# Column-halved final down projection: last-layer PE units, DVE residual adds and output stores

A Trainium2 kernel in raw Bass, reviewed for correctness before it was run.

## The reference

~~~python
import math
import jax, jax.numpy as jnp
from jax import lax
import numpy as np
D_MODEL = 1024
BATCH = 1
SEQ = 512
DEPTH = 2
DA_HEADS = 4
DA_QK = 64
DA_V = 2 * DA_QK
DA_WIDTH = DA_HEADS * DA_V
ROPE_DIM = DA_QK // 4
ROPE_THETA = 500000.0
Q_BLOCK = 128
SC_WIDTH = 256
SC_CONV = 3
S5_WIDTH = 256
S5_GROUP = 16
S5_GROUPS = S5_WIDTH // S5_GROUP
S5_STATE = 64
M2_HEADS = 4
M2_HEAD_DIM = 64
M2_WIDTH = M2_HEADS * M2_HEAD_DIM
M2_GROUPS = 2
M2_STATE = 128
M2_CONV = 4
M2_CHUNK = 128
M2_XBC = M2_WIDTH + 2 * M2_GROUPS * M2_STATE
D_MIX = DA_WIDTH + SC_WIDTH + S5_WIDTH + M2_WIDTH
OFF_Q = 0
OFF_K = OFF_Q + DA_WIDTH
OFF_V = OFF_K + DA_WIDTH
OFF_SC = OFF_V + DA_WIDTH
OFF_S5 = OFF_SC + 3 * SC_WIDTH
OFF_M2Z = OFF_S5 + S5_WIDTH
OFF_M2XBC = OFF_M2Z + M2_WIDTH
OFF_M2DT = OFF_M2XBC + M2_XBC
D_PROJ = OFF_M2DT + M2_HEADS
D_FF = 2816
FFN_CONV = 3
EPS = 1e-6
kernel_name = "hybrid_parallel_heads_diffattn_shortconv_s5_ssd"
def rmsnorm(x, g):
    xf = x.astype(jnp.float32)
    y = xf * lax.rsqrt(jnp.mean(xf * xf, axis=-1, keepdims=True) + EPS)
    return (y * g.astype(jnp.float32)).astype(x.dtype)
def causal_dwconv(x, w):
    k_w, ch = w.shape
    return lax.conv_general_dilated(
        x, w[:, None, :].astype(x.dtype), window_strides=(1,), padding=[(k_w - 1, 0)],
        dimension_numbers=('NWC', 'WIO', 'NWC'), feature_group_count=ch)
def rope_tables(seq):
    inv = 1.0 / (ROPE_THETA ** (jnp.arange(0, ROPE_DIM, 2, dtype=jnp.float32) / ROPE_DIM))
    ang = jnp.arange(seq, dtype=jnp.float32)[:, None] * inv[None, :]
    return jnp.cos(ang), jnp.sin(ang)
def partial_rope(x, cos, sin):
    xr = x[..., :ROPE_DIM].astype(jnp.float32)
    half = ROPE_DIM // 2
    x1, x2 = xr[..., :half], xr[..., half:]
    c = cos[:, None, None, :]
    s = sin[:, None, None, :]
    rot = jnp.concatenate([x1 * c - x2 * s, x1 * s + x2 * c], axis=-1).astype(x.dtype)
    return jnp.concatenate([rot, x[..., ROPE_DIM:]], axis=-1)
def diff_attention(q, k, v, lam, lambda_init, sub_g):
    bsz, seq, nh, _, d = q.shape
    nb = seq // Q_BLOCK
    scale = d ** -0.5
    qb = q.reshape(bsz, nb, Q_BLOCK, nh, 2, d).transpose(1, 0, 2, 3, 4, 5)
    kpos = jnp.arange(seq)
    def block(args):
        qi, i = args
        s = jnp.einsum('bqhcd,bkhcd->bhcqk', qi, k).astype(jnp.float32) * scale
        qpos = i * Q_BLOCK + jnp.arange(Q_BLOCK)
        s = jnp.where(kpos[None, :] <= qpos[:, None], s, -jnp.inf)
        p = jax.nn.softmax(s, axis=-1)
        a = p[:, :, 0] - lam * p[:, :, 1]
        return jnp.einsum('bhqk,bkhe->bqhe', a.astype(v.dtype), v)
    o = lax.map(block, (qb, jnp.arange(nb)))
    o = o.transpose(1, 0, 2, 3, 4).reshape(bsz, seq, nh, 2 * d)
    o = rmsnorm(o, sub_g) * (1.0 - lambda_init)
    return o.reshape(bsz, seq, nh * 2 * d)
def s5_mixer(u, lam_re, lam_im, log_dt, b_re, b_im, c_re, c_im, d_skip, w_glu, b_glu):
    bsz, seq, _ = u.shape
    f32 = jnp.float32
    uf = u.astype(f32).reshape(bsz, seq, S5_GROUPS, S5_GROUP)
    lam = lax.complex(lam_re.astype(f32), lam_im.astype(f32))
    dt = jnp.exp(log_dt.astype(f32))[:, None]
    lam_bar = jnp.exp(lam * dt)
    b = lax.complex(b_re.astype(f32), b_im.astype(f32))
    b_bar = ((lam_bar - 1.0) / lam)[..., None] * b
    bu = jnp.einsum('bsgh,gph->bsgp', uf.astype(jnp.complex64), b_bar)
    a = jnp.broadcast_to(lam_bar, bu.shape)
    def comb(e1, e2):
        a1, x1 = e1
        a2, x2 = e2
        return a2 * a1, a2 * x1 + x2
    _, xs = lax.associative_scan(comb, (a, bu), axis=1)
    c = lax.complex(c_re.astype(f32), c_im.astype(f32))
    y = jnp.einsum('bsgp,ghp->bsgh', xs, c).real \
        + d_skip.astype(f32).reshape(S5_GROUPS, S5_GROUP) * uf
    y = y.reshape(bsz, seq, S5_WIDTH)
    g = jax.nn.gelu(y)
    out = g * jax.nn.sigmoid(g @ w_glu.astype(f32) + b_glu.astype(f32))
    return out.astype(u.dtype)
def segsum(a):
    cs = jnp.cumsum(a, axis=-1)
    seg = cs[..., :, None] - cs[..., None, :]
    n = a.shape[-1]
    return jnp.where(jnp.tril(jnp.ones((n, n), dtype=bool)), seg, -jnp.inf)
def ssd_chunked(x, a, b, c):
    bsz, seq, nh, hp = x.shape
    ns = b.shape[-1]
    nc = seq // M2_CHUNK
    x = x.reshape(bsz, nc, M2_CHUNK, nh, hp)
    b = b.reshape(bsz, nc, M2_CHUNK, nh, ns)
    c = c.reshape(bsz, nc, M2_CHUNK, nh, ns)
    a = a.reshape(bsz, nc, M2_CHUNK, nh).transpose(0, 3, 1, 2)
    a_cs = jnp.cumsum(a, axis=-1)
    decay = jnp.exp(segsum(a))
    scores = jnp.einsum('bclhn,bcshn->bhcls', c, b) * decay
    y_diag = jnp.einsum('bhcls,bcshp->bclhp', scores, x)
    decay_states = jnp.exp(a_cs[..., -1:] - a_cs)
    states = jnp.einsum('bclhn,bhcl,bclhp->bchpn', b, decay_states, x)
    chunk_decay = jnp.exp(a_cs[..., -1])
    def step(h, inp):
        st, dec = inp
        return dec[..., None, None] * h + st, h
    h0 = jnp.zeros((bsz, nh, hp, ns), jnp.float32)
    _, h_in = lax.scan(step, h0, (states.transpose(1, 0, 2, 3, 4), chunk_decay.transpose(2, 0, 1)))
    h_in = h_in.transpose(1, 0, 2, 3, 4)
    y_off = jnp.einsum('bclhn,bchpn,bhcl->bclhp', c, h_in, jnp.exp(a_cs))
    return (y_diag + y_off).reshape(bsz, seq, nh, hp)
def mamba2_mixer(z, xbc, dt_raw, conv_w, conv_b, dt_bias, a_log, d_skip, norm_g):
    bsz, seq, _ = z.shape
    f32 = jnp.float32
    xbc = jax.nn.silu((causal_dwconv(xbc, conv_w) + conv_b.astype(xbc.dtype)).astype(f32))
    xs = xbc[..., :M2_WIDTH].reshape(bsz, seq, M2_HEADS, M2_HEAD_DIM)
    bm = xbc[..., M2_WIDTH:M2_WIDTH + M2_GROUPS * M2_STATE].reshape(bsz, seq, M2_GROUPS, M2_STATE)
    cm = xbc[..., M2_WIDTH + M2_GROUPS * M2_STATE:].reshape(bsz, seq, M2_GROUPS, M2_STATE)
    rep = M2_HEADS // M2_GROUPS
    bm = jnp.repeat(bm, rep, axis=2)
    cm = jnp.repeat(cm, rep, axis=2)
    dt = jax.nn.softplus(dt_raw.astype(f32) + dt_bias.astype(f32))
    a = -jnp.exp(a_log.astype(f32))
    y = ssd_chunked(xs * dt[..., None], a * dt, bm, cm)
    y = y + d_skip.astype(f32)[:, None] * xs
    y = y.reshape(bsz, seq, M2_WIDTH)
    y = rmsnorm(y * jax.nn.silu(z.astype(f32)), norm_g)
    return y.astype(z.dtype)
def setup_inputs(seed: int = 0) -> dict:
    key = jax.random.key(seed)
    ks = iter(jax.random.split(key, 48))
    f32 = jnp.float32
    def nrm(shape, scale):
        return jax.random.normal(next(ks), shape, f32) * scale
    L = DEPTH
    n = jnp.arange(S5_STATE, dtype=f32)
    m2_dt = jnp.exp(jax.random.uniform(next(ks), (L, M2_HEADS), f32, math.log(1e-3), math.log(1e-1)))
    return {
        "x": nrm((BATCH, SEQ, D_MODEL), 1.0),
        "ln1_g": 1.0 + nrm((L, D_MODEL), 0.02),
        "w_in": nrm((L, D_MODEL, D_PROJ), D_MODEL ** -0.5),
        "qk_norm_g": 1.0 + nrm((L, 2, DA_QK), 0.02),
        "da_lambda": nrm((L, 4, DA_QK), 0.1),
        "subln_g": 1.0 + nrm((L, DA_V), 0.02),
        "sc_conv_w": nrm((L, SC_CONV, SC_WIDTH), SC_CONV ** -0.5),
        "s5_lam_re": -0.5 + nrm((L, S5_GROUPS, S5_STATE), 0.01),
        "s5_lam_im": math.pi * n + nrm((L, S5_GROUPS, S5_STATE), 0.01),
        "s5_log_dt": jax.random.uniform(next(ks), (L, S5_GROUPS), f32, math.log(1e-3), math.log(1e-1)),
        "s5_b_re": nrm((L, S5_GROUPS, S5_STATE, S5_GROUP), (2 * S5_GROUP) ** -0.5),
        "s5_b_im": nrm((L, S5_GROUPS, S5_STATE, S5_GROUP), (2 * S5_GROUP) ** -0.5),
        "s5_c_re": nrm((L, S5_GROUPS, S5_GROUP, S5_STATE), (2 * S5_STATE) ** -0.5),
        "s5_c_im": nrm((L, S5_GROUPS, S5_GROUP, S5_STATE), (2 * S5_STATE) ** -0.5),
        "s5_d": nrm((L, S5_WIDTH), 1.0),
        "s5_w_glu": nrm((L, S5_WIDTH, S5_WIDTH), S5_WIDTH ** -0.5),
        "s5_b_glu": nrm((L, S5_WIDTH), 0.01),
        "m2_conv_w": nrm((L, M2_CONV, M2_XBC), M2_CONV ** -0.5),
        "m2_conv_b": nrm((L, M2_XBC), 0.01),
        "m2_dt_bias": m2_dt + jnp.log(-jnp.expm1(-m2_dt)),
        "m2_a_log": jnp.log(jax.random.uniform(next(ks), (L, M2_HEADS), f32, 1.0, 16.0)),
        "m2_d": 1.0 + nrm((L, M2_HEADS), 0.1),
        "m2_norm_g": 1.0 + nrm((L, M2_WIDTH), 0.02),
        "w_out": nrm((L, D_MIX, D_MODEL), D_MIX ** -0.5),
        "ln2_g": 1.0 + nrm((L, D_MODEL), 0.02),
        "ffn_w_gate": nrm((L, D_MODEL, D_FF), D_MODEL ** -0.5),
        "ffn_w_up": nrm((L, D_MODEL, D_FF), D_MODEL ** -0.5),
        "ffn_conv_w": nrm((L, FFN_CONV, D_FF), FFN_CONV ** -0.5),
        "ffn_w_down": nrm((L, D_FF, D_MODEL), D_FF ** -0.5),
    }
def reference(x, ln1_g, w_in, qk_norm_g, da_lambda, subln_g, sc_conv_w,
              s5_lam_re, s5_lam_im, s5_log_dt, s5_b_re, s5_b_im, s5_c_re, s5_c_im,
              s5_d, s5_w_glu, s5_b_glu, m2_conv_w, m2_conv_b, m2_dt_bias, m2_a_log,
              m2_d, m2_norm_g, w_out, ln2_g, ffn_w_gate, ffn_w_up, ffn_conv_w, ffn_w_down):
    bsz, seq, _ = x.shape
    cos, sin = rope_tables(seq)
    for l in range(DEPTH):
        h = rmsnorm(x, ln1_g[l])
        proj = h @ w_in[l]
        q = proj[..., OFF_Q:OFF_K].reshape(bsz, seq, DA_HEADS, 2, DA_QK)
        k = proj[..., OFF_K:OFF_V].reshape(bsz, seq, DA_HEADS, 2, DA_QK)
        v = proj[..., OFF_V:OFF_SC].reshape(bsz, seq, DA_HEADS, DA_V)
        q = partial_rope(rmsnorm(q, qk_norm_g[l, 0]), cos, sin)
        k = partial_rope(rmsnorm(k, qk_norm_g[l, 1]), cos, sin)
        lam_p = da_lambda[l].astype(jnp.float32)
        lambda_init = 0.8 - 0.6 * math.exp(-0.3 * l)
        lam = jnp.exp(jnp.sum(lam_p[0] * lam_p[1])) - jnp.exp(jnp.sum(lam_p[2] * lam_p[3])) + lambda_init
        o_a = diff_attention(q, k, v, lam, lambda_init, subln_g[l])
        sc_b = proj[..., OFF_SC:OFF_SC + SC_WIDTH]
        sc_c = proj[..., OFF_SC + SC_WIDTH:OFF_SC + 2 * SC_WIDTH]
        sc_h = proj[..., OFF_SC + 2 * SC_WIDTH:OFF_S5]
        o_b = sc_b * causal_dwconv(sc_c * sc_h, sc_conv_w[l])
        o_c = s5_mixer(proj[..., OFF_S5:OFF_M2Z], s5_lam_re[l], s5_lam_im[l], s5_log_dt[l],
                       s5_b_re[l], s5_b_im[l], s5_c_re[l], s5_c_im[l], s5_d[l],
                       s5_w_glu[l], s5_b_glu[l])
        o_d = mamba2_mixer(proj[..., OFF_M2Z:OFF_M2XBC], proj[..., OFF_M2XBC:OFF_M2DT],
                           proj[..., OFF_M2DT:D_PROJ], m2_conv_w[l], m2_conv_b[l],
                           m2_dt_bias[l], m2_a_log[l], m2_d[l], m2_norm_g[l])
        mixed = jnp.concatenate([o_a.astype(x.dtype), o_b.astype(x.dtype),
                                 o_c.astype(x.dtype), o_d.astype(x.dtype)], axis=-1)
        x = x + mixed @ w_out[l]
        h2 = rmsnorm(x, ln2_g[l])
        g = causal_dwconv(h2 @ ffn_w_gate[l], ffn_conv_w[l])
        x = x + (jax.nn.silu(g) * (h2 @ ffn_w_up[l])) @ ffn_w_down[l]
    return x
_drawn_inputs = setup_inputs
def setup_inputs(seed=0):
    import zlib
    import numpy as np
    out = dict(_drawn_inputs(seed))
    spreads = {}
    factors = {'qk_norm_g': 3.908,
     'subln_g': 4.395,
     's5_lam_re': 64.0,
     's5_lam_im': 40.824,
     's5_log_dt': 43.856,
     's5_b_re': 56.184,
     's5_b_im': 57.08,
     's5_c_re': 56.608,
     's5_c_im': 57.816,
     's5_b_glu': 64.0,
     'm2_conv_b': 8.0,
     'm2_d': 6.594,
     'm2_norm_g': 5.089,
     'ln2_g': 3.127}
    for name, (base, spread) in spreads.items():
        noise = np.random.default_rng([zlib.crc32(name.encode()), seed]).standard_normal(out[name].shape)
        drawn = base * np.exp(spread * noise) if base else spread * noise
        out[name] = __import__('jax').numpy.asarray(drawn.astype(out[name].dtype))
    for name, factor in factors.items():
        out[name] = (out[name] * factor).astype(out[name].dtype)
    return out
~~~

## The kernel before

This version passed the check below.

Parts that the change does not touch are left out, as marked.

~~~python
from contextlib import ExitStack
import numpy as np
import concourse.bass as bass
from concourse import mybir
F32 = mybir.dt.float32
F32R = mybir.dt.float32r
BF16 = mybir.dt.bfloat16
ALU = mybir.AluOpType
ACT = mybir.ActivationFunctionType
AX = mybir.AxisListType.X
L = 2
D, T, P = 1024, 512, 128
KD = D // P
NQ = T // P
HEADS, QK = 4, 64
ROPE = 16
ROT0, ROT1 = QK - ROPE, QK + ROPE
THETA = 500000.0
SJ, SH = 8, 32
M2H, M2P = 4, 64
FF, FHALF = 22, 11
MIXC, MIXA, MIXB, MIXD = 0, 2, 6, 8
MIXED = 10
KLATE, KEARLY = MIXB, MIXED - MIXB
STEPS = HEADS * NQ
CH, NC = 4, T // 4
BLOCKS = 3
GROUPS = -(-2 * SJ // BLOCKS)
BESIDE = [1, 5, 7, 9, 13, STEPS - 1]
GATES = 3
V_BANK = [0, 1, 6, 7]
HEAD_BANK = [0, 0, 2, 6]
WHOLE_MEAN = 5
EPS = 1e-6
NIN = 28
FINE, COARSE = 32, 16
NT = FINE + COARSE
NEG = -1e30
INV2PI = float(np.float32(1 / (2 * np.pi)))
ROUND = float(1.5 * 2**23)
# ... lines 41 to 43 left out
PI_CAP = 3.1415925
CONSTS, _o = {}, 0
for _name, _n in [("ident", P), ("ones", P), ("tri", P), ("block", P), ("cap", P), ("pick", 4)]:
    CONSTS[_name] = slice(_o, _o + _n)
    _o += _n
NCONST = _o
# ... lines 50 to 55 left out
NPAR = _o
PRE, _o = {}, 0
for _name, _n in [("dal", 4 * QK), ("linit", 1), ("mask", P)]:
    PRE[_name] = slice(_o, _o + _n)
    _o += _n
NPRE = _o
RATES = L * SJ
def build(nc, A):
    with ExitStack() as ctx:
        arena_end = [0]
        def sb(name, shape, dt=F32, at=None):
            size = int(np.prod(shape[1:])) * (2 if dt == BF16 else 4)
            size = -(-size // 32) * 32
            off = arena_end[0] if at is None else at
            if at is None:
                arena_end[0] += size
            offsets[name] = off
            return nc.alloc_sbuf_tensor_at(name, list(shape), dt, offset=base + off)
        def sem(name):
            return ctx.enter_context(nc.semaphore(name))
# ... lines 76 to 94 left out
        G = sb("G", [P, 6, T])
# ... lines 96 to 110 left out
        m2buf = [(G[:, 1], G[:, 2]), (G[:, 3], ex[0][:, :])]
        pre_end = [offsets["ml"] + MIXB * T * 4]
        def early(name, shape, dt=F32):
            t = sb(name, shape, dt, at=pre_end[0])
# ... lines 115 to 118 left out
        lam2 = early("lam2", [P, L, 2])
        assert pre_end[0] <= offsets["ml"] + MIXD * T * 4
        pre_end[0] = offsets["ml"] + MIXD * T * 4
        ones0 = early("ones_first", [P, P])
        phases = []
# ... lines 124 to 135 left out
        cf = sb("cf", [P, 2, SJ, SH])
        local = [sb(f"s5_local{i}", [P, 4, P], at=offsets["mh"] + (4 + i) * T * 4) for i in range(2)]
        rho_powers = sb("rho_powers", [P, SJ, CH + 1])
        powers = sb("powers", [P, 2, SJ, CH + 1])
# ... lines 140 to 146 left out
        partner1 = sb("partner", [P, T], at=offsets["hst"])
        partner = (G[:, 5, :], partner1[:, :])
        par_all = sb("par_all", [P, L, NPAR])
        cst = sb("cst", [P, NCONST])
        rotary = sb("rotary", [P, 2, T])
        cbf = sb("cbf", [P, 2, P], BF16)
        block_r = sb("block_r", [P, P], F32R)
        s16 = sb("s16", [P, 12, NQ * M2H])
        mlam_all = sb("mlam_all", [P, L])
        token_rms = sb("token_rms", [P, NQ])
        soft = sb("soft", [P, 2, 8])
        assert arena_end[0] <= arena_bytes, (arena_end[0], arena_bytes)
        bank = [ctx.enter_context(nc.psum_tensor(f"bank{b}", [P, T], F32)) for b in range(8)]
        ident, ones, tri, block1, cap = [
            cst[:, CONSTS[k]] for k in ("ident", "ones", "tri", "block", "cap")]
        pick = cst[:, CONSTS["pick"]]
        cosT, sinT = rotary[:, 0, :], rotary[:, 1, :]
        eps = eps_all[:, :]
        adt = s16[:, 3, :]
        dve_bank = [sem(f"dve_bank{b}") for b in range(8)]
        act_bank = [sem(f"act_bank{b}") for b in range(8)]
        dve_free = [sem(f"dve_free{b}") for b in range(8)]
        act_free = [sem(f"act_free{b}") for b in range(8)]
        unit_done, unit_out, resid = sem("unit_done"), sem("unit_out"), sem("resid")
        raw_full = [sem(f"raw_full{p}") for p in range(2)]
        wh_full, wh_free, wl_full = sem("wh_full"), sem("wh_free"), sem("wl_full")
        x_loaded = [sem(f"x_loaded{k}") for k in range(KD)]
        rates_loaded, lam_go, lam_exp, mask_ready = [sem(n) for n in ("rates_loaded", "lam_go", "lam_exp", "mask_ready")]
        ones_ready, sq_summed = sem("ones_ready"), sem("sq_summed")
        pre_loaded, par_loaded, cst_loaded, late_loaded = [
            sem(n) for n in ("pre_loaded", "par_loaded", "cst_loaded", "late_loaded")]
        mats_full, out_done = sem("mats_full"), sem("out_done")
        dve_own, pool_own = sem("dve_own"), sem("pool_own")
        par_ready, setup_exp, setup_exp_done, phase_ready, phase_sin = [
            sem(n) for n in ("par_ready", "setup_exp", "setup_exp_done", "phase_ready", "phase_sin")]
        xh_full, sq_full, sq_free, xk_ready, rms_ready = [
            sem(n) for n in ("xh_full", "sq_full", "sq_free", "xk_ready", "rms_ready")]
        wdt_ready, dt_ready, dt_abs, dt_exp, adt_ready = [
            sem(n) for n in ("wdt_ready", "dt_ready", "dt_abs", "dt_exp", "adt_ready")]
        conv_out, xbc_silu, decay_go, decay_exp, z_silu = [
            sem(n) for n in ("conv_out", "xbc_silu", "decay_go", "decay_exp", "z_silu")]
        xbt_ready, logs_ready, m2_exp, mix_ready, mix_read = [
            sem(n) for n in ("xbt_ready", "logs_ready", "m2_exp", "mix_ready", "mix_read")]
        yz_ready, m2sq_ready, m2_rms = sem("yz_ready"), sem("m2sq_ready"), sem("m2_rms")
        tab_full, cf_ready, s5_scanned = sem("tab_full"), sem("cf_ready"), sem("s5_scanned")
        powered_ready, states_ready, b_copied, kernels_copied, local_copied, y_copied = [
            sem(n) for n in ("powered_ready", "states_ready", "b_copied", "kernels_copied", "local_copied", "y_copied")]
        chunked = [sem(f"u_chunked{i}") for i in range(2)]
        y_back = [sem(f"y_back{i}") for i in range(2)]
# ... lines 196 to 206 left out
        head_copied, osq_ready, head_ln, onorm_done = [
            sem(n) for n in ("head_copied", "osq_ready", "head_ln", "onorm_done")]
        g_ready, g_silu, h_ready, h_high, hid_ready = [
            sem(n) for n in ("g_ready", "g_silu", "h_ready", "h_high", "hid_ready")]
        def counter():
            at = {}
# ... lines 213 to 224 left out
        def unit_out_of(l, s):
            return l * (NIN - NQ + 4 * FHALF) + s + 1
        def par_of(l, name, i=0, n=1):
            return par_all[:, l, PARAMS[name][0] + i:PARAMS[name][0] + i + n]
        G_FIRST, G_IN, G_OE, G_OL, G_GU, G_DN = (A["w_first"], KD * P), (A["w_in"], KD * P), \
            (A["w_oe"], KEARLY * P), (A["w_ol"], KLATE * P), \
            (A["w_gu"], KD * P), (A["w_dn"], FHALF * P)
        UNITS = []
        for _l in range(L):
            UNITS += [(G_FIRST, _l, i) for i in range(2)] + [(G_IN, _l, i) for i in range(NIN - 2)]
            UNITS += [(G_OE, _l, i) for i in range(8)] + [(G_OL, _l, i) for i in range(8)]
            for _h in range(2):
                UNITS += [(G_GU, _l, _h * 2 * FHALF + i) for i in range(2 * FHALF)]
                UNITS += [(G_DN, _l, _h * 8 + i) for i in range(8)]
        COLS = [group[1] for group, _, _ in UNITS]
        def unit_bank(s):
            return s % 4 if 2 <= s <= 9 else s % 2
        blk = ctx.enter_context(nc.Block())
        @blk.sync
        def _(sp):
            def weights(g):
                (src, cols), l, i = UNITS[g]
                if g >= 2:
                    sp.wait_ge(wl_full, g - 1)
                s = g % (len(UNITS) // L) - 4
                if 16 <= s < 24:
                    sp.wait_ge(unit_out, unit_out_of(g // (len(UNITS) // L), s))
                    for to, of in ((0, 1), (1, 0)):
                        sp.dma_start(partner[s % 2][ROT0 + to:ROT1:2, :],
                                     G[ROT0 + of:ROT1:2, s % 2, :]).then_inc(partner_in[s % 2], 16)
                sp.dma_start(raw[:, g % 2, 0:cols], src[l, i]).then_inc(raw_full[g % 2], 16)
            sp.dma_start(rates[:, :], A["rates"]).then_inc(rates_loaded, 16)
            sp.dma_start(par_all[:, :, :], A["par"]).then_inc(par_loaded, 16)
            for i in range(KD):
                sp.dma_start(x[:, i, :], A["x"][:, i, :]).then_inc(x_loaded[i], 16)
                if i == 0:
                    weights(0)
            weights(1)
            sp.dma_start(cst[:, :], A["cst"]).then_inc(cst_loaded, 16)
            sp.dma_start(pre[:, :, :], A["pre"]).then_inc(pre_loaded, 16)
            for g in range(2, len(UNITS)):
                weights(g)
                l, s = divmod(g, len(UNITS) // L)
                if s == 2:
                    if l:
                        sp.wait_ge(glu_full, 2 * l)
                    sp.dma_start(bmat[:, :, :, :], A["bmat"][l]).then_inc(mats_full, 16)
                    sp.dma_start(wglu[:, :, :], A["wglu"][l]).then_inc(mats_full, 16)
                if g == 2:
                    sp.dma_start(rotary[:, :, :], A["rotary"]).then_inc(late_loaded, 16)
                    sp.dma_start(cmat[:, :, :, :], A["cmat"]).then_inc(late_loaded, 16)
                if 11 <= s <= 14:
                    i = (s - 11) // 2
                    if s % 2:
                        sp.wait_ge(unit_out, unit_out_of(l, 8 + i))
                    for r in range(2 * (s - 11) % 4, 2 * (s - 11) % 4 + 2):
                        for j in range(4):
                            sp.dma_start(u_chunks[SH * r:SH * r + SH, 4 * i + j, :],
                                         u[SH * j:SH * j + SH, i, (CH - 1 - r) * NC:(CH - r) * NC]).then_inc(chunked[i], 16)
                if s in (20, 21, 26, 27):
                    i = (s - 20) // 6
                    if s in (20, 26):
                        sp.wait_ge(y_copied, 2 * l + i + 1)
                    for t in range(2 * ((s - 20) % 6), 2 * ((s - 20) % 6) + 2):
                        for j in range(4):
                            sp.dma_start(y_turned[SH * j:SH * j + SH, i, t * NC:(t + 1) * NC],
                                         y_chunk[i][SH * t:SH * t + SH, j * NC:(j + 1) * NC]).then_inc(y_back[i], 16)
            for i in range(KD):
                sp.wait_ge(resid, L * 4 * KD - KD + i + 1)
                sp.dma_start(A["out"][:, i, :], x[:, i, :]).then_inc(out_done, 16)
            sp.wait_ge(out_done, 16 * KD)
        @blk.gpsimd
        def _(pool):
            nth = counter()
            own, owned = chain(pool_own)
            tt = nc.gpsimd.tensor_tensor
            unit = iter(range(len(UNITS)))
            temp_free = []
            def low():
                g = next(unit)
                p, cols = g % 2, COLS[g]
                pool.wait_ge(wh_full, g + 1)
                if g >= 2:
                    pool.wait_ge(unit_done, g - 1)
                tt(wl[:, p, 0:cols], raw[:, p, 0:cols], wh[:, p, 0:cols].bitcast(F32),
                   ALU.subtract).then_inc(wl_full, 1)
            def after(i):
                own(i)
                pool.wait_ge(pool_own, owned())
            def table(l, i, c):
                if i == c == 0:
                    pool.wait_ge(unit_out, unit_out_of(l, 0))
                shape, js = [P, 4, COARSE, FINE // CH], slice(4 * i, 4 * i + 4)
                coarse = [rot[:, l, k, js, FINE:NT].unsqueeze(3).broadcast_to(shape) for k in range(2)]
                fine = [rot[:, l, k, js, 0:FINE:CH].unsqueeze(2).broadcast_to(shape) for k in range(2)]
                out, t = [k[:, :].rearrange("p (j a b) -> p j a b", j=4, a=COARSE) for k in (tab[i][c], s5t)]
                own(tt(out, coarse[c], fine[0], ALU.mult))
                after(tt(t, coarse[1 - c], fine[1], ALU.mult))
                w = tt(tab[i][c][:, :], tab[i][c][:, :], s5t[:, :], ALU.add if c else ALU.subtract)
                if c:
                    w.then_inc(tab_full, 1)
                    pool.wait_ge(tab_full, 2 * l + i + 1)
                else:
                    after(w)
            def power_terms(l, n):
# ... lines 330 to 333 left out
                if n % 3 == 2:
                    tt(powered[:, c], powered[:, c], product[:], ALU.add if c else ALU.subtract).then_inc(powered_ready, 1)
                    pool.wait_ge(powered_ready, 2 * l + c + 1)
                    return
# ... lines 338 to 340 left out
            def state_terms(l, n):
                shape, c = [P, SJ, CH, SH], n // 3
                if n % 3 == 2:
                    tt(c_state[c][:], c_state[c][:], product[:], ALU.subtract if c else ALU.add).then_inc(states_ready, 1)
                    pool.wait_ge(states_ready, 2 * l + c + 1)
                    return
# ... lines 347 to 376 left out
            for l in range(L):
                low()
                for s in range(NIN - 1):
# ... lines 380 to 401 left out
                    if s in (15, 21):
                        s5_imaginary(l, (s - 15) // 6)
                for _ in range(16 + 2 * (2 * FHALF + 8)):
                    low()
        @blk.tensor
        def _(pe):
# ... lines 408 to 410 left out
            free_at = {}
            number = iter(range(len(UNITS)))
            def claim(b, freed, k=1):
                if b in free_at:
                    pe.wait_ge(*free_at[b])
                if freed is xbc_silu:
                    raised(unit_out)
                free_at[b] = (freed, raised(freed, k))
            def unit(b, K, hi, lo, out, ready=None, within=None, each=None):
                g = next(number)
                p = g % 2
                assert b % 2 == p
                pe.wait_ge(wh_full, g + 1)
                claim(b, out)
                parts = [range(K)] if ready is None else [range(K - 1), [K - 1]]
                for part, ks in enumerate(parts):
                    for k in ks:
                        if ready is not None:
                            if each is not None:
                                each(k)
                            pe.wait_ge(ready, nth(ready))
                        mm(bank[b][:, :], wh[:, p, k * P:(k + 1) * P], lo[:, k, :], start=(k == 0), stop=False)
                        if ready is not None:
                            w = mm(bank[b][:, :], wh[:, p, k * P:(k + 1) * P], hi[:, k, :], start=False, stop=False)
                    if ready is None:
                        for k in ks:
                            w = mm(bank[b][:, :], wh[:, p, k * P:(k + 1) * P], hi[:, k, :], start=False, stop=False)
                    if ks[-1] == K - 1:
                        w.then_inc(wh_free, 1)
                    if within is not None:
                        within()
                    if part == 0:
                        pe.wait_ge(wl_full, g + 1)
                    for k in ks:
                        w = mm(bank[b][:, :], wl[:, p, k * P:(k + 1) * P], hi[:, k, :], start=False, stop=(k == K - 1))
                w.then_inc(unit_done, 1)
            def units(n, K, hi, lo, out, ready=None):
                for i in range(n):
                    unit(i % 2, K, hi, lo, out, ready if i == 0 else None)
            def first_square(k):
                if k == 0:
                    pe.wait_ge(ones_ready, 1)
                    claim(7, act_free[7])
                pe.wait_ge(sq_full, nth(sq_full))
                w = mm(bank[7][:, :], ones0[:, :], G[:, k % 2, :], start=(k == 0), stop=(k == KD - 1))
                w.then_inc(*((sq_summed, 1) if k < KD - 1 else (act_bank[7], 1)))
            def rms_sum():
                nth(sq_full, KD)
                pe.wait_ge(sq_free, nth(sq_free, KD))
                claim(7, act_free[7])
                mm(bank[7][:, :], ones, ssum[:, :], start=True, stop=True).then_inc(act_bank[7], 1)
            def dt_rows():
                pe.wait_ge(wdt_ready, nth(wdt_ready))
                claim(5, dve_free[5])
                for k in range(KD):
                    r = SH * (k % 4)
                    w = mm(bank[5][r:r + SH, :], wdt[:, k, :], x[:, k, :], start=(k < 4), stop=(k >= 4))
                w.then_inc(dve_bank[5], 1)
            def dt_turn():
                pe.wait_ge(dve_free[5], raised(dve_free[5], 0))
                claim(5, dve_free[5])
                for t in range(NQ):
                    w = mm(bank[5][:, t * M2H:(t + 1) * M2H], G[:, 5, t * P:(t + 1) * P], pick, start=True, stop=True)
                w.then_inc(dve_bank[5], 1)
            def s5_inputs(l, n):
                pe.wait_ge(powered_ready, 2 * l + (1 if n < 2 else 2))
                claim(6, b_copied)
                for k in range(BLOCKS * n, min(BLOCKS * (n + 1), 2 * SJ)):
                    at = (k % BLOCKS) * P
# ... lines 480 to 482 left out
            def s5_kernels(l):
                pe.wait_ge(cf_ready, nth(cf_ready))
                claim(6, kernels_copied)
                for i in range(2):
                    for c in range(2):
# ... lines 488 to 491 left out
            def s5_windows(l, i):
                pe.wait_ge(kernels_copied, l + 1)
                claim(6, local_copied)
                by_time = bank[6][:, :].rearrange("p (j t o) -> p t j o", j=4, t=CH)
                for t in range(CH):
                    w = nc.tensor.transpose(by_time[:, t], kernels[:, i, t:t + CH, :].rearrange("p a b -> p (a b)"), ident)
                w.then_inc(act_bank[6], 1)
            def s5_in(l, i):
                pe.wait_ge(b_copied, GROUPS * (l + 1))
                pe.wait_ge(chunked[i], 16 * 16 * (l + 1))
                claim(2, s5x_ready)
                claim(3, dve_free[3])
                for c in range(2):
                    for j in range(4):
# ... lines 506 to 584 left out
            def qk_mean(l, t):
# ... lines 586 to 594 left out
                mm(bank[4][:, :], block_r[:, :], sq_high[:, :], start=True, stop=False)
                mm(bank[4][:, :], block_r[:, :], sq_low[:, :], start=False, stop=True).then_inc(act_bank[4], 1)
            def v_unit(l, j):
                g = next(number)
                p = g % 2
                pe.wait_ge(wh_full, g + 1)
                passes = ((xl, wh), (xh, wh), (xh, wl))
                for part, (x_part, w_part) in enumerate(passes):
                    if part == 2:
                        pe.wait_ge(wl_full, g + 1)
                    for t in (2, 3, 0, 1):
                        if j == part == 0:
# ... lines 607 to 613 left out
                    if part == 1:
                        w.then_inc(wh_free, 1)
                    if part == 2:
                        w.then_inc(unit_done, 1)
            def token_norm():
                claim(4, token_ready)
# ... lines 620 to 622 left out
            def scores(n):
# ... lines 624 to 635 left out
                for b in banks:
                    mm(bank[b][:, last], cbf[:, 0, :], cbf[:, 1, :], start=False, stop=True).then_inc(dve_bank[b], 1)
            def turn(n):
                pe.wait_ge(probs_ready, nth(probs_ready))
# ... lines 640 to 660 left out
            for l in range(L):
# ... lines 662 to 731 left out
                for n in range(STEPS):
                    if n + 2 < STEPS:
                        scores(n + 2)
                    if n == BESIDE[-1]:
                        unit(1, KEARLY, early_hi, early_lo, resid)
                    turn(n)
                    if n == GATES:
                        s5_glu()
                    if n == BESIDE[0]:
                        pe.wait_ge(mixed_ready, nth(mixed_ready, KEARLY))
                    if n in BESIDE[:-1]:
                        unit(BESIDE.index(n) % 2, KEARLY, early_hi, early_lo, resid)
                    if n == 1:
                        pe.wait_ge(v_ready, HEADS * (l + 1))
                    if n:
                        attend(l, n - 1)
                    if n > NQ and n % NQ == 2:
                        head_sum(HEAD_BANK[n // NQ - 1])
                attend(l, STEPS - 1)
                unit(0, KEARLY, early_hi, early_lo, resid)
                head_sum(HEAD_BANK[HEADS - 1])
                unit(1, KEARLY, early_hi, early_lo, resid)
                units(8, KLATE, mh, ml, resid, mixed_ready)
                unit(0, KD, xh, xl, unit_out, xk_ready)
                rms_sum()
                unit(1, KD, xh, xl, unit_out)
                units(2 * FHALF - 2, KD, xh, xl, unit_out)
                units(8, FHALF, mh, ml, resid, hid_ready)
                units(2 * FHALF, KD, xh, xl, unit_out)
                units(8, FHALF, mh, ml, resid, hid_ready)
        @blk.scalar
        def _(act):
            fn = nc.scalar.activation
            nth = counter()
            unit = iter(range(len(UNITS)))
            normed = iter(range(KD * (2 * L)))
            def flat(ap):
                return ap.rearrange("p a b -> p (a b)")
            def prep(n=1):
                for _ in range(n):
                    g = next(unit)
                    p, cols = g % 2, COLS[g]
                    act.wait_ge(raw_full[p], 16 * (g // 2 + 1))
                    if g >= 2:
                        act.wait_ge(wh_free, g - 1)
                    fn(wh[:, p, 0:cols], raw[:, p, 0:cols], ACT.Copy).then_inc(wh_full, 1)
            def norm_tile(l, k, gain, arrived=None):
                n, p = next(normed), k % 2
                if arrived is None:
                    act.wait_ge(resid, nth(resid))
                else:
                    act.wait_ge(arrived[k], 16)
                fn(xh[:, k, :], x[:, k, :], ACT.Copy, scale=par_of(l, gain, k)).then_inc(xh_full, 1)
                if arrived is None:
# ... lines 786 to 790 left out
            logged = counter()
            def rsqrt_mean(out, b, n, done):
                fn(out, bank[b][:, :], ACT.Ln, scale=1.0 / n, bias=eps).then_inc(act_free[b], 1)
                act.wait_ge(act_free[b], logged(act_free[b]))
                fn(out, out, ACT.Exp, scale=-0.5).then_inc(done, 1)
            def ln_exp_tables():
                nc.scalar.preload_act_table_set("natural_log_exp_and_others")
# ... lines 798 to 801 left out
            def emit(tile, buf):
                act.wait_ge(em_full, nth(em_full))
                fn(mh[:, tile, :], buf, ACT.Copy).then_inc(em_high, 1)
            ln_exp_tables()
            act.wait_ge(setup_exp, 1)
# ... lines 807 to 817 left out
            for l in range(L):
# ... lines 819 to 837 left out
                def s5_copy(i):
                    for k, (out, b) in enumerate(((sD, 2), (sB, 3))):
# ... lines 840 to 842 left out
                        fn(out[:, :], bank[b][:, :], ACT.Copy).then_inc(s5w_ready, 1)
                def s5_weights(out, cols, done):
                    act.wait_ge(act_bank[6], nth(act_bank[6]))
                    fn(out, cols, ACT.Copy).then_inc(done, 1)
                def s5_inputs(n):
                    cols = min(BLOCKS, 2 * SJ - BLOCKS * n) * P
# ... lines 849 to 855 left out
                def v_copy(t):
                    if t == 1:
                        act.wait_ge(unit_done, l * (len(UNITS) // L) + NIN)
                    else:
                        act.wait_ge(act_bank[V_BANK[t]], nth(act_bank[V_BANK[t]]))
# ... lines 861 to 982 left out
                def ffn_tile(i, first):
# ... lines 984 to 988 left out
                    act.wait_ge(h_ready, nth(h_ready))
                    fn(mh[:, i, :], G[:, 3, :], ACT.Copy).then_inc(h_high, 1)
                for half in range(2):
                    for i in range(FHALF):
# ... lines 993 to 995 left out
                    if half == 0:
                        prep(KD)
                nth(resid, KD)
                if l + 1 < L:
                    for k in range(KD):
                        norm_tile(l + 1, k, "g1")
                        prep()
                else:
                    prep(KD - 2)
        @blk.vector
        def _(dve):
# ... lines 1007 to 1010 left out
            MUL, ADD, SUB = ALU.mult, ALU.add, ALU.subtract
# ... lines 1012 to 1028 left out
            def scaled(out, b, order="p t -> p t", **sizes):
                dve.wait_ge(unit_done, nth(unit_done))
                tt(out, bank[b][:, :].rearrange(order, **sizes), rbc[:, :].rearrange(order, **sizes), MUL).then_inc(unit_out, 1)
                return outs(unit_out)
            def taps(out, p, weights, bias=None):
                n = len(weights)
                if bias is None:
                    after(ts(out, pad[:, p, 4:4 + T], weights[n - 1], None, MUL))
                else:
                    after(ts(out, pad[:, p, 4:4 + T], weights[n - 1], bias, MUL, ADD))
                for k in range(1, n - 1):
                    after(stt(out, pad[:, p, 4 - k:4 - k + T], weights[n - 1 - k], out, MUL, ADD))
                return stt(out, pad[:, p, 5 - n:5 - n + T], weights[0], out, MUL, ADD)
            def taps_in_bank(b, p, weights, bias):
                n, out = len(weights), bank[b][:, :]
                after(ts(out, pad[:, p, 4:4 + T], weights[n - 1], bias, MUL, ADD))
                for k in range(1, n - 1):
                    after(stt(out, pad[:, p, 4 - k:4 - k + T], weights[n - 1 - k], out, MUL, ADD))
                stt(out, pad[:, p, 5 - n:5 - n + T], weights[0], out, MUL, ADD).then_inc(conv_out, 1)
            def emit_low(tile, buf):
                dve.wait_ge(em_high, nth(em_high))
                tt(ml[:, tile, :], buf, mh[:, tile, :].bitcast(F32), SUB).then_inc(mixed_ready, 1)
            def residual(o, p):
                dve.wait_ge(unit_done, nth(unit_done))
                tt(x[:, o, :], x[:, o, :], bank[p][:, :], ADD).then_inc(resid, 1)
            def finish_x(l, gain):
                after(nc.vector.memset(ssum[:, :], 0.0))
                residual(0, 0)
                for k in range(KD - 1):
                    residual(k + 1, 1 - k % 2)
                    norm_tile(l, k, gain, sums(sq_free))
                norm_tile(l, KD - 1, gain, sums(sq_free))
            def parameters(l):
                w = par_of(l, "wdt", 0, KD * M2H).rearrange("p (k h) -> p k h", k=KD)
                after(nc.vector.memset(wdt[:, :, :], 0.0))
                gain = par_of(l, "g1", 0, KD).unsqueeze(2).broadcast_to([P, KD, M2H])
                ts(par_of(l, "subg"), par_of(l, "subg"), par_of(l, "oneml"), None, MUL)
                ts(par_of(l, "partg"), par_of(l, "partg"), QK ** -0.5, None, MUL)
                after(ts(par_of(l, "qkg"), par_of(l, "qkg"), QK ** -0.5, None, MUL))
                tt(wdt[:, :, 0:M2H], w, gain, MUL).then_inc(wdt_ready, 1)
            def dt_scaled():
                dve.wait_ge(dve_bank[5], nth(dve_bank[5]))
                tt(G[:, 5, :], bank[5][:, :], rbc[:, :], MUL).then_inc(dve_free[5], 1)
                freed(dve_free[5])
            def small(i):
                return bank[5][:, 32 + 16 * i:48 + 16 * i]
            def m2_dt(l):
                a, e, raw_dt = s16[:, 0, :], s16[:, 1, :], small(0)
                by_head = [P, NQ, M2H]
                dve.wait_ge(dve_bank[5], nth(dve_bank[5]))
# ... lines 1079 to 1110 left out
            def s5_angles():
# ... lines 1112 to 1126 left out
                own(tt(flat(thl), flat(th), thh[:, :].bitcast(F32), SUB))
            def s5_phases(l, part):
                ph, kk, lo = [flat(t[:]) for t in phases[l]]
                shape, js = [P, SJ, NT], slice(l * SJ, (l + 1) * SJ)
# ... lines 1131 to 1157 left out
            def s5_values(l):
# ... lines 1159 to 1163 left out
                N, M, A_, B_, C_, D_ = [t[:, l] for t in (nre, nim, a, b, c, d)]
# ... lines 1165 to 1183 left out
            def lambdas():
                dve.wait_ge(pre_loaded, 16)
                copy(cbf[:, 1, :], pre[:, 0, PRE["mask"]]).then_inc(mask_ready, 1)
                for l in range(L):
                    dal = pre[:, l, PRE["dal"]].rearrange("p (a b c) -> p a b c", a=2, b=2)
                    after(tt(lprod[:, :, :], dal[:, :, 0, :], dal[:, :, 1, :], MUL))
                    w = nc.vector.tensor_reduce(lam2[:, l, :], lprod[:, :, :], AX, ADD)
                    after(w) if l + 1 < L else w.then_inc(lam_go, 1)
            def lambda_factors():
                dve.wait_ge(late_loaded, 32)
# ... lines 1194 to 1196 left out
            a5, c5, e5 = [t[:, :] for t in (sA, sE, sE)]
            def s5_rotate(l, j, part):
                cs, sn = [t[:, :] for t in tab[j]]
                re, im = bank[2][:, :], bank[3][:, :]
# ... lines 1201 to 1343 left out
            def ffn_tile(l, half, i):
# ... lines 1345 to 1352 left out
                dve.wait_ge(h_high, nth(h_high))
                tt(ml[:, i, :], G[:, 3, :], mh[:, i, :].bitcast(F32), SUB).then_inc(hid_ready, 1)
            own(nc.vector.memset(pad[:, :, :], 0.0))
            dve.wait_ge(rates_loaded, 16)
# ... lines 1357 to 1367 left out
            for l in range(L):
# ... lines 1369 to 1372 left out
                for s in range(2, NIN):
# ... lines 1374 to 1451 left out
                    if s >= NIN - NQ:
                        nth(unit_done)
                    if 17 <= s <= 18:
                        s5_rotate(l, 1, s - 17)
# ... lines 1456 to 1464 left out
                for n in range(STEPS):
                    if n - 1 in BESIDE:
                        residual(BESIDE.index(n - 1), BESIDE.index(n - 1) % 2)
                    if n + 1 < STEPS:
                        combine(l, n + 1)
# ... lines 1470 to 1486 left out
                emit_low(MIXA + HEADS - 2, ssum[:, :])
                residual(KD - 3, 1)
                head_out(l, HEADS - 1)
                residual(KD - 2, 0)
                head_emit(l, HEADS - 1)
                emit_low(MIXA + HEADS - 1, ssum[:, :])
                residual(KD - 1, 1)
                dve.wait_ge(mixed_ready, MIXED * (l + 1))
                finish_x(l, "g2")
                dve.wait_ge(rms_ready, 2 * l + 2)
                for i in range(FHALF):
                    ffn_tile(l, 0, i)
                    if l + 1 < L:
                        if 1 <= i <= 5:
                            for part in range(2 * i - 2, min(2 * i, 9)):
                                s5_phases(l + 1, part)
                        if i == 8:
                            s5_values(l + 1)
                for o in range(KD):
                    residual(o, o % 2)
                for i in range(FHALF):
                    ffn_tile(l, 1, i)
                if l + 1 < L:
                    parameters(l + 1)
                    finish_x(l + 1, "g1")
                else:
                    for o in range(KD):
                        residual(o, o % 2)
PAIRS = [d for i in range(ROPE // 2) for d in (i, i + ROPE // 2)]
PLAIN = list(range(ROPE, QK))
QK_ROWS = [(0, d) for d in PLAIN + PAIRS] + [(1, d) for d in PAIRS + PLAIN]
def constants():
    c = np.zeros((P, NCONST), np.float32)
    r = np.arange(P)
    c[:, CONSTS["ident"]] = np.eye(P)
    c[:, CONSTS["ones"]] = 1
    c[:, CONSTS["tri"]] = r[:, None] <= r[None, :]
    cos, sin = np.ones((P, T)), np.zeros((P, T))
    inv = (1.0 / (THETA ** (np.arange(0, ROPE, 2, dtype=np.float32) / ROPE))).astype(np.float32)
    ang = np.arange(T, dtype=np.float32)[:, None] * inv[None, :]
    half = ROPE // 2
    for row, (_, dim) in enumerate(QK_ROWS):
        if dim < ROPE:
            cos[row] = np.cos(ang[:, dim % half])
            sin[row] = np.sin(ang[:, dim % half]) * (-1 if dim < half else 1)
    c[:, CONSTS["block"]] = r[:, None] // QK == r[None, :] // QK
    c[:, CONSTS["pick"]] = r[:, None] % SH == np.arange(M2H)[None, :]
    c[:, CONSTS["cap"]] = np.where(r[None, :] >= r[:, None], 0.0, NEG)
    return c, np.stack([cos, sin], axis=1).astype(np.float32)
def layout(inp):
    def units(w, first_k=0, K=None):
        K = w.shape[1] // P if K is None else K
# ... lines 1539 to 1548 left out
    w_v = w[:, :, b:c].reshape(L, NQ, 2, P, T).transpose(0, 1, 3, 2, 4).reshape(L, NQ, P, KD * P)
    w_in = np.concatenate([units(np.concatenate(order, axis=2)), w_v], axis=1)
    w_first = np.ascontiguousarray(w_in[:, :2])
    gu = np.stack([units(inp["ffn_w_gate"]), units(inp["ffn_w_up"])], axis=2).reshape(L, 2 * FF, P, KD * P)
    dn = np.stack([units(inp["ffn_w_down"], h * FHALF, FHALF) for h in range(2)], axis=1).reshape(L, 16, P, FHALF * P)
    par = np.zeros((P, L, NPAR), np.float32)
    def put(name, value):
# ... lines 1556 to 1610 left out
def kernel(**inputs):
# ... lines 1612 to 1616 left out
    A = {k[3:]: nc.dram_tensor(k, a.shape, mybir.dt.from_np(a.dtype), kind="ExternalInput").ap()
         for k, a in arrays.items()}
    A["out"] = nc.dram_tensor("out_x", (P, KD, T), F32, kind="ExternalOutput").ap()
# ... lines 1620 to 1623 left out
~~~

## The change

The change shortens the tail of the kernel. In the last layer's final down projection, output tiles 1 to 7 run their low-weight pass in two column halves, each with its own completion signal. VectorE can then add the first 256 columns to `x` and the output DMA can store them while TensorE finishes the other 256. Tile 0 keeps the ordinary matmul unit, but its residual add and store are also split in two.

~~~diff
--- before.py
+++ after.py
@@ -9,8 +9,9 @@
 ACT = mybir.ActivationFunctionType
 AX = mybir.AxisListType.X
 L = 2
 D, T, P = 1024, 512, 128
+THALF = T // 2
 KD = D // P
 NQ = T // P
 HEADS, QK = 4, 64
 ROPE = 16
@@ -167,8 +168,9 @@
         act_bank = [sem(f"act_bank{b}") for b in range(8)]
         dve_free = [sem(f"dve_free{b}") for b in range(8)]
         act_free = [sem(f"act_free{b}") for b in range(8)]
         unit_done, unit_out, resid = sem("unit_done"), sem("unit_out"), sem("resid")
+        half_done, half_resid = sem("half_done"), sem("half_resid")
         raw_full = [sem(f"raw_full{p}") for p in range(2)]
         wh_full, wh_free, wl_full = sem("wh_full"), sem("wh_free"), sem("wl_full")
         x_loaded = [sem(f"x_loaded{k}") for k in range(KD)]
         rates_loaded, lam_go, lam_exp, mask_ready = [sem(n) for n in ("rates_loaded", "lam_go", "lam_exp", "mask_ready")]
@@ -289,11 +291,13 @@
                         for j in range(4):
                             sp.dma_start(y_turned[SH * j:SH * j + SH, i, t * NC:(t + 1) * NC],
                                          y_chunk[i][SH * t:SH * t + SH, j * NC:(j + 1) * NC]).then_inc(y_back[i], 16)
             for i in range(KD):
-                sp.wait_ge(resid, L * 4 * KD - KD + i + 1)
-                sp.dma_start(A["out"][:, i, :], x[:, i, :]).then_inc(out_done, 16)
-            sp.wait_ge(out_done, 16 * KD)
+                for part, signal in ((0, half_resid), (1, resid)):
+                    sp.wait_ge(signal, (L * 4 * KD - KD if part else 0) + i + 1)
+                    cols = slice(part * THALF, part * THALF + THALF)
+                    sp.dma_start(A["out"][:, i, cols], x[:, i, cols]).then_inc(out_done, 16)
+            sp.wait_ge(out_done, 32 * KD)
         @blk.gpsimd
         def _(pool):
             nth = counter()
             own, owned = chain(pool_own)
@@ -443,8 +447,25 @@
                         pe.wait_ge(wl_full, g + 1)
                     for k in ks:
                         w = mm(bank[b][:, :], wl[:, p, k * P:(k + 1) * P], hi[:, k, :], start=False, stop=(k == K - 1))
                 w.then_inc(unit_done, 1)
+            def halved_unit(b, K, hi, lo, out):
+                g = next(number)
+                p = g % 2
+                pe.wait_ge(wh_full, g + 1)
+                claim(b, out)
+                for k in range(K):
+                    mm(bank[b][:, :], wh[:, p, k * P:(k + 1) * P], lo[:, k, :], start=(k == 0), stop=False)
+                for k in range(K):
+                    w = mm(bank[b][:, :], wh[:, p, k * P:(k + 1) * P], hi[:, k, :], start=False, stop=False)
+                w.then_inc(wh_free, 1)
+                pe.wait_ge(wl_full, g + 1)
+                for part, done in ((0, half_done), (1, unit_done)):
+                    cols = slice(part * THALF, part * THALF + THALF)
+                    for k in range(K):
+                        w = mm(bank[b][:, cols], wl[:, p, k * P:(k + 1) * P], hi[:, k, cols], start=False, stop=(k == K - 1),
+                               skip_group_check=(part == 1))
+                    w.then_inc(done, 1)
             def units(n, K, hi, lo, out, ready=None):
                 for i in range(n):
                     unit(i % 2, K, hi, lo, out, ready if i == 0 else None)
             def first_square(k):
@@ -757,9 +778,14 @@
                 unit(1, KD, xh, xl, unit_out)
                 units(2 * FHALF - 2, KD, xh, xl, unit_out)
                 units(8, FHALF, mh, ml, resid, hid_ready)
                 units(2 * FHALF, KD, xh, xl, unit_out)
-                units(8, FHALF, mh, ml, resid, hid_ready)
+                if l + 1 < L:
+                    units(8, FHALF, mh, ml, resid, hid_ready)
+                else:
+                    unit(0, FHALF, mh, ml, resid, hid_ready)
+                    for o in range(1, KD):
+                        halved_unit(o % 2, FHALF, mh, ml, resid)
         @blk.scalar
         def _(act):
             fn = nc.scalar.activation
             nth = counter()
@@ -1050,8 +1076,13 @@
                 tt(ml[:, tile, :], buf, mh[:, tile, :].bitcast(F32), SUB).then_inc(mixed_ready, 1)
             def residual(o, p):
                 dve.wait_ge(unit_done, nth(unit_done))
                 tt(x[:, o, :], x[:, o, :], bank[p][:, :], ADD).then_inc(resid, 1)
+            def half_residual(o, p):
+                for part, done, signal in ((0, half_done, half_resid), (1, unit_done, resid)):
+                    cols = slice(part * THALF, part * THALF + THALF)
+                    dve.wait_ge(done, nth(done))
+                    tt(x[:, o, cols], x[:, o, cols], bank[p][:, cols], ADD).then_inc(signal, 1)
             def finish_x(l, gain):
                 after(nc.vector.memset(ssum[:, :], 0.0))
                 residual(0, 0)
                 for k in range(KD - 1):
@@ -1509,10 +1540,14 @@
                 if l + 1 < L:
                     parameters(l + 1)
                     finish_x(l + 1, "g1")
                 else:
-                    for o in range(KD):
-                        residual(o, o % 2)
+                    dve.wait_ge(unit_done, nth(unit_done))
+                    for part, signal in ((0, half_resid), (1, resid)):
+                        cols = slice(part * THALF, part * THALF + THALF)
+                        tt(x[:, 0, cols], x[:, 0, cols], bank[0][:, cols], ADD).then_inc(signal, 1)
+                    for o in range(1, KD):
+                        half_residual(o, o % 2)
 PAIRS = [d for i in range(ROPE // 2) for d in (i, i + ROPE // 2)]
 PLAIN = list(range(ROPE, QK))
 QK_ROWS = [(0, d) for d in PLAIN + PAIRS] + [(1, d) for d in PAIRS + PLAIN]
 def constants():
~~~

## The check

The check is the build for the chip, then a run in the instruction-level simulator with its race detector on. The run must end, and the outputs must be finite and agree with the reference within bounds. The ways it can end:

A. it passes
B. a data race: two accesses to the same memory (SBUF, PSUM or DRAM) that nothing orders, a PSUM bank conflict among them
C. a semaphore race: a wait that different increments can meet, or an increment or clear that is not ordered with a wait and can change what the wait sees
D. deadlock or hang: instructions wait on each other for ever, whether the build finds the cycle, the simulator stops, or the run times out
E. NaN or inf turns up in an output or on the way
F. wrong values: finite, but they differ from the reference by more than the check allows
G. a read of memory that was never written or still holds another tile's data, or an access out of bounds
H. the build refuses the kernel: no space, an operand or instruction that the hardware rules do not allow, or a check of the builder such as low-precision accumulation
I. the chip stops the program with an error

## The review, before the run

**PSUM bank shared by PE and DVE (riskiest).** In `halved_unit` the low-weight pass runs twice over one bank. Part 0 writes `bank[b][:, 0:256]`, and its last matmul raises `half_done`. PE then goes straight to part 1, eleven matmuls (`FHALF` = 11) into `bank[b][:, 256:512]`, with no wait in between.

`half_residual` waits `half_done` and issues `tt(x[:, o, cols], x[:, o, cols], bank[p][:, cols], ADD)`, which reads columns 0:256 of that bank. Nothing orders this read against part 1's writes. PE next waits for DVE's reads of this bank only at `claim` for tile o+2.

The bytes are disjoint, but the bank and all four partition quadrants are the same. A bank holds 512 fp32 values per partition, so the two halves are one bank. The Trainium skill's PSUM page says a TensorE write and a VectorE access to one bank and quadrant at the same time collide even at disjoint columns. It says to guard by bank rather than by address.

The overlap is not a narrow window. Eleven matmuls of 256 columns take about 1.2 µs even at one column per 2.4 GHz cycle. A DVE read of 256 fp32 from PSUM takes roughly 0.4 µs and starts just as part 1 starts. It recurs for o = 1..7. Elsewhere in the visible code `claim` hands over whole banks, and `unit` signals only after its last write.

**Accumulation group.** The first pass uses `start=(k == 0)` over all 512 columns, so the written bits are set everywhere and both halves accumulate. Part 0's `stop` closes the group, and part 1 carries on with `skip_group_check`. No `start` falls between the halves, so the values are right. The skip removes the objection to the group but adds no ordering. `mm` is defined in omitted lines; if it is the plain matmul builder, the keyword should go through.

**Bank reuse.** `claim(b, out)` waits for the `resid` of tile o-2, raised by the second DVE half. The first half is earlier in the same DVE stream. `parameters` already relies on a later instruction's signal to cover earlier ones (`subg`, `partg`). Safe.

**Counts.**
- `half_done`: PE raises it 7 times (o = 1..7); DVE waits for 1..7.
- `unit_done`: one per unit as before. DVE consumes one for tile 0 and seven in `half_residual`.
- `resid`: one per tile, so the total stays `L * 4 * KD` = 64. SP waits for 57..64.
- `half_resid`: 8 increments, with tile 0 included; SP waits for 1..8.
- `out_done`: 16 DMAs of 16 make 256 = `32 * KD`.
- `wh_free` and `wl_full` keep one step per unit, so the ACT, Pool and SP weight pipelines advance as before.

No deadlock: DVE needs `half_done` before `unit_done`, and PE raises them in that order. Each new semaphore has one producing engine, so no wait can be met by the wrong increment.

**SBUF and output.** Each store reads exactly the columns whose add signalled. A store of columns 0:256 may overlap the DVE write of 256:512, but those bytes are disjoint and SBUF has no bank rule of this kind. No later instruction writes `x`. Tile 0's two adds run after the complete unit, so they have no bank overlap with PE.

**Shapes and numerics.** `hi[:, k, cols]`, the bank slice and the `x` slice are all [128, 256]. Each output element receives the same products in the same k order as before. Nothing is read unwritten.

**Least trust:** the `half_done` increment on part 0, which lets DVE into a bank that PE is still writing. Whether the check fails depends on the detector treating the bank as the unit of conflict. If it compares only bytes, the rest holds.

Chances: A 0.25, B 0.65, C 0.01, D 0.01, E 0.01, F 0.01, G 0.01, H 0.03, I 0.02.

Forecast: B.

## The result

The version failed with a data race.

~~~text
PsumBankConflict: PSUM bank conflict (core 0): DVE READ(bank1) and the earlier PE WRITE(bank1) both use PSUM bank 1, partitions 0-31, and nothing orders them: the earlier instruction is PE instruction #5542 and engine DVE is only synchronized with PE instructions through #5531. Two engines may not access one 2048-byte PSUM bank within the same 32-partition quadrant at the same time, reads included and whether or not their bytes overlap (here partitions 0-127 on PE and 0-127 on DVE): the bank is one single-ported RAM per partition and the hardware does not arbitrate. On trn2 the NEFF runs to completion and NRT reports TRAINIUM_NC_ERROR_TYPE_PSUM_COLLISION (NRT_EXEC_COMPLETED_WITH_ERR, code 1004), a colliding read can return corrupted data and a colliding Activation or DVE write is mostly dropped; measured for every pairing of a PE write, an Activation read or write and a DVE read or write in one block, clean across quadrants and across banks. Order the two with a semaphore wait, or put them on different banks. (neuron-cc's scheduler fences such pairs, in a pass concourse does not run; Tile serializes the accesses to each PSUM bank.)
Prior Instruction I-8196 :  PE Matmult out=[dt.float32@bank1_set+256:[[512, 128], [1, 256]]] in=[dt.float32r@mh_52_set+5376:[[5632, 128], [1, 256]], dt.float32r@wl_56_set+2688:[[2816, 128], [1, 128]]] start_tensor_calc=False stop_tensor_calc=True tile_size=(128, 128) tile_position=(0, 0)  update:S[unit_done]++1
Current Instruction I-12320 : DVE TensorTensor wait:S[half_done]>=1 out=[dt.float32@x_49_set+512:[[4096, 128], [1, 256]]] in=[dt.float32@x_49_set+512:[[4096, 128], [1, 256]], dt.float32@bank1_set:[[512, 128], [1, 256]]] op=AluOpType.add  update:S[half_resid]++1
~~~

## The repair

A later version passed the same check. Against the failing version:

~~~diff
--- before.py
+++ after.py
@@ -445,31 +445,32 @@
                         within()
                     if part == 0:
                         pe.wait_ge(wl_full, g + 1)
                     for k in ks:
                         w = mm(bank[b][:, :], wl[:, p, k * P:(k + 1) * P], hi[:, k, :], start=False, stop=(k == K - 1))
                 w.then_inc(unit_done, 1)
             def halved_unit(b, K, hi, lo, out):
                 g = next(number)
                 p = g % 2
+                halves = [(bank[b + 2 * i], slice(i * THALF, i * THALF + THALF)) for i in range(2)]
                 pe.wait_ge(wh_full, g + 1)
                 claim(b, out)
-                for k in range(K):
-                    mm(bank[b][:, :], wh[:, p, k * P:(k + 1) * P], lo[:, k, :], start=(k == 0), stop=False)
-                for k in range(K):
-                    w = mm(bank[b][:, :], wh[:, p, k * P:(k + 1) * P], hi[:, k, :], start=False, stop=False)
+                claim(b + 2, out, 0)
+                for moving in (lo, hi):
+                    for to, cols in halves:
+                        for k in range(K):
+                            w = mm(to[:, 0:THALF], wh[:, p, k * P:(k + 1) * P], moving[:, k, cols],
+                                   start=(k == 0 and moving is lo), stop=False)
                 w.then_inc(wh_free, 1)
                 pe.wait_ge(wl_full, g + 1)
-                for part, done in ((0, half_done), (1, unit_done)):
-                    cols = slice(part * THALF, part * THALF + THALF)
+                for (to, cols), done in zip(halves, (half_done, unit_done)):
                     for k in range(K):
-                        w = mm(bank[b][:, cols], wl[:, p, k * P:(k + 1) * P], hi[:, k, cols], start=False, stop=(k == K - 1),
-                               skip_group_check=(part == 1))
+                        w = mm(to[:, 0:THALF], wl[:, p, k * P:(k + 1) * P], hi[:, k, cols], start=False, stop=(k == K - 1))
                     w.then_inc(done, 1)
             def units(n, K, hi, lo, out, ready=None):
                 for i in range(n):
                     unit(i % 2, K, hi, lo, out, ready if i == 0 else None)
             def first_square(k):
                 if k == 0:
                     pe.wait_ge(ones_ready, 1)
                     claim(7, act_free[7])
                 pe.wait_ge(sq_full, nth(sq_full))
@@ -1075,19 +1076,19 @@
                 dve.wait_ge(em_high, nth(em_high))
                 tt(ml[:, tile, :], buf, mh[:, tile, :].bitcast(F32), SUB).then_inc(mixed_ready, 1)
             def residual(o, p):
                 dve.wait_ge(unit_done, nth(unit_done))
                 tt(x[:, o, :], x[:, o, :], bank[p][:, :], ADD).then_inc(resid, 1)
             def half_residual(o, p):
                 for part, done, signal in ((0, half_done, half_resid), (1, unit_done, resid)):
                     cols = slice(part * THALF, part * THALF + THALF)
                     dve.wait_ge(done, nth(done))
-                    tt(x[:, o, cols], x[:, o, cols], bank[p][:, cols], ADD).then_inc(signal, 1)
+                    tt(x[:, o, cols], x[:, o, cols], bank[p + 2 * part][:, 0:THALF], ADD).then_inc(signal, 1)
             def finish_x(l, gain):
                 after(nc.vector.memset(ssum[:, :], 0.0))
                 residual(0, 0)
                 for k in range(KD - 1):
                     residual(k + 1, 1 - k % 2)
                     norm_tile(l, k, gain, sums(sq_free))
                 norm_tile(l, KD - 1, gain, sums(sq_free))
             def parameters(l):
                 w = par_of(l, "wdt", 0, KD * M2H).rearrange("p (k h) -> p k h", k=KD)
~~~

## Which parts matter

Each of these was run through the same check:

- only the part of the repair at lines 454 to 466 (from `pe.wait_ge(wh_full, g + 1)`) of the failing version: gave wrong values ("output 0 (1, 512, 1024): relative error 1.256e+00 (under 2e-2 is asked for); farthest at (0, 310, 194): 102.79225158691406 for -4.539428234100342")
- only the part of the repair at lines 1084 to 1084 (from `tt(x[:, o, cols], x[:, o, cols], bank[p][:, cols], ADD).then_inc(signa`) of the failing version: failed with a data race, as before

## Why

The fault lies in the two-part loop at the end of `halved_unit`, together with the first trip of `half_residual`.

Both parts of the low-weight pass write one bank. Part 0 writes `bank[b][:, 0:256]`, and its eleventh matmul raises `half_done`. PE then issues the eleven matmuls of part 1 into columns 256:512 of the same bank, with no wait between the parts.

On DVE, part 0 of `half_residual` waits for `half_done` only, and then reads `bank[p][:, cols]`. Nothing orders that read against part 1's writes.

The message can be matched to a trip.
- The DVE instruction has `wait:S[half_done]>=1`. Its `x` offset is 512, so it handles `o` = 1, columns 0:256, in bank 1.
- The PE instruction writes `bank1_set+256`. Its `mh` offset is 5376 = 10·512 + 256, so k = 10 in the upper half.
- Its `wl` offset is 2688 = 1408 + 10·128, which is p = 1, k = 10. With `update:S[unit_done]++1`, it is the last matmul of part 1.
- DVE is synchronised through PE #5531 and the conflicting write is #5542. The gap is 11 = `FHALF`, exactly part 1. So #5531 is the matmul that raised `half_done`.

The byte ranges are disjoint. The tool's rule is per bank and quadrant, "whether or not their bytes overlap".

The repair gives each half its own bank. `halves` pairs `bank[b]` with columns 0:256 and `bank[b + 2]` with columns 256:512. Each bank gets its own `start` and `stop`, so `skip_group_check` is no longer needed. On DVE, part 1 now reads `bank[p + 2 * part][:, 0:THALF]`. When `half_done` arrives, PE's remaining writes for that tile go to the other bank. This cures the fault: the two engines are no longer in one bank at the same time, and the overlap of the halves is kept.

The runs of parts show what each side does.
- The PE part alone gave wrong values, not a race, so moving the second half to another bank is what removes the conflict. DVE then still read columns 256:512 of `bank[p]` for part 1. The repaired unit does not write those columns, so older contents of the bank were added. The farthest error, at token 310, lies in the upper half.
- The DVE line alone still raced. For part 0 it yields the same read as before, and PE still wrote both halves into one bank.

Both parts are therefore needed: the first for the race, the second so that the reader follows the data.

`claim(b + 2, out, 0)` guards reuse of banks 2 and 3. It was not removed on its own in any run, so its separate need is not run. The SP stores, the tile 0 adds and the semaphore totals are unchanged by the repair and had no part in the fault.

A smaller cure would make DVE wait once for the tile's `unit_done` before both adds. It would give up the overlap (not run).

The evidence does not settle whether the failing version's values would have been right. Nor does it show how much time the halving saves.

## On a chip

Yes, it can be expected to do harm on a chip. The Trainium skill's PSUM page reports that on trn2 a TensorE write and a VectorE read in one bank and quadrant at the same time raise `PSUM_COLLISION` (status 1004) even at disjoint columns, and that colliding reads mostly return wrong data, which would go into `x` and the output. How often the two would meet in this kernel was not measured.

## The review in hindsight

The review was right, and it named the pair the tool reported. The deciding step was to follow PE past the increment: PE "goes straight to part 1, eleven matmuls (`FHALF` = 11) into `bank[b][:, 256:512]`, with no wait in between". It then asked what the DVE read had waited for. The distance of 11 between #5531 and #5542 confirms that count.

It also refused disjoint columns as a defence, since both halves lie in one bank, and it saw that `skip_group_check` adds no ordering.

The estimate of 1.2 µs against 0.4 µs shows that a collision on a chip is plausible. The tool's finding itself rests on missing order, not on durations.

The quarter left for a pass rested on the thought that the detector might compare "only bytes". The check's own list names "a PSUM bank conflict" among the data races, and the bank rule was already at hand from the PSUM page, so the hedge was wide.

## What to carry to other kernels

When a PSUM result is split so that a reader can start early, check whether the writer's remaining work stays in the same bank and quadrant. Disjoint columns of one bank are not enough; give each part its own bank, or signal only after the last write to the bank, and in either case check that the next write to a bank waits for its reader. Count which matmuls come after the early increment and before the writer next waits for that reader: if the reader has waited for nothing later, they are unordered with it. When a part moves to another bank, move the reader's bank and columns too, or it may read old contents.
